# A change to a kernel

A Trainium2 kernel in raw Bass. Each change is traced through the code before it is run; then its result is given, and at the end why.

## The inputs

From the reference program:

~~~python
D_MODEL = 1024
BATCH = 1
SEQ = 2048
DEPTH = 1
CHUNK = 64
D_MIX = D_MODEL
ATTN_WIDTH = D_MIX // 2
HEAD_DIM = 64
N_HEADS = ATTN_WIDTH // HEAD_DIM
N_KV_HEADS = 2
GQA_GROUP = N_HEADS // N_KV_HEADS
WINDOW = 128
WINDOW_CHUNKS = WINDOW // CHUNK
ROPE_THETA = 500000.0
ROPE_DIM = HEAD_DIM // 4
POOL_WIDTH = D_MIX - ATTN_WIDTH
POOL_WINDOWS = (2, 4, 8, 16)
POOL_GROUP = POOL_WIDTH // len(POOL_WINDOWS)
KV_WIDTH = N_KV_HEADS * HEAD_DIM
IN_COLS = ATTN_WIDTH + 2 * KV_WIDTH + POOL_WIDTH
N_EXPERTS = 128
EXPERT_DIM = 256
TOP_K = 8
N_EXPERT_GROUPS = 8
TOPK_GROUPS = 4
ROUTED_SCALE = 2.5
SHARED_DIM = EXPERT_DIM
EXPERT_BLOCK = 128
EPS = 1e-6
N_MOD = 6
kernel_name = "hybrid_swa_sink_pool_moe_adaln_block"
_drawn_inputs = setup_inputs
def setup_inputs(seed: int = 0) -> dict:
    key = jax.random.key(seed)
    ks = jax.random.split(key, 24)
    nrm = lambda k, shape, s: jax.random.normal(k, shape, jnp.float32) * s
    L, D, E, F = DEPTH, D_MODEL, N_EXPERTS, EXPERT_DIM
    x = nrm(ks[0], (BATCH, SEQ, D), 1.0)
    c = nrm(ks[1], (BATCH, D), 1.0)
    offs = jax.random.randint(ks[2], (BATCH, 1), 0, 4096, dtype=jnp.int32)
    positions = (offs + jnp.arange(SEQ, dtype=jnp.int32)[None, :]).astype(jnp.int32)
    return {
        "x": x,
        "c": c,
        "positions": positions,
        "ada_w": nrm(ks[3], (L, D, N_MOD * D), 0.5 * D ** -0.5),
        "ada_b": nrm(ks[4], (L, N_MOD * D), 0.02),
        "norm1_g": 1.0 + nrm(ks[5], (L, D), 0.02),
        "w_in": nrm(ks[6], (L, D, IN_COLS), D ** -0.5),
        "attn_sinks": nrm(ks[7], (L, N_HEADS), 0.5),
        "pool_w": nrm(ks[8], (L, len(POOL_WINDOWS), POOL_GROUP, POOL_GROUP), POOL_GROUP ** -0.5),
        "pool_scale": 1.0 + nrm(ks[9], (L, POOL_WIDTH), 0.1),
        "w_out": nrm(ks[10], (L, D_MIX, D), D_MIX ** -0.5),
        "norm2_g": 1.0 + nrm(ks[11], (L, D), 0.02),
        "w_router": nrm(ks[12], (L, D, E), D ** -0.5),
        "router_bias": nrm(ks[13], (L, E), 0.01),
        "w_gate_e": nrm(ks[14], (L, E, D, F), D ** -0.5),
        "w_up_e": nrm(ks[15], (L, E, D, F), D ** -0.5),
        "w_down_e": nrm(ks[16], (L, E, F, D), F ** -0.5),
        "w_sh_gate": nrm(ks[17], (L, D, SHARED_DIM), D ** -0.5),
        "w_sh_up": nrm(ks[18], (L, D, SHARED_DIM), D ** -0.5),
        "w_sh_down": nrm(ks[19], (L, SHARED_DIM, D), SHARED_DIM ** -0.5),
        "final_g": 1.0 + nrm(ks[20], (D,), 0.02),
    }
def setup_inputs(seed=0):
    import zlib
    import numpy as np
    out = dict(_drawn_inputs(seed))
    spreads = {}
    factors = {'norm1_g': 3.485, 'attn_sinks': 200.0, 'final_g': 26.835}
    for name, (base, spread) in spreads.items():
        noise = np.random.default_rng([zlib.crc32(name.encode()), seed]).standard_normal(out[name].shape)
        drawn = base * np.exp(spread * noise) if base else spread * noise
        out[name] = __import__('jax').numpy.asarray(drawn.astype(out[name].dtype))
    for name, factor in factors.items():
        out[name] = (out[name] * factor).astype(out[name].dtype)
    return out
~~~

## The kernel

This version passes the check below. Parts that the changes do not touch are left out, as marked.

~~~python
import concourse.bass as bass
from concourse import mybir
from contextlib import ExitStack
import numpy as np
P = 128
T = 2048
D = 1024
KD = D // P
NT = T // P
HD = 64
NH = 8
QW = NH * HD
# ... lines 13 to 18 left out
E = 128
F = 256
TOPK = 8
NG = 8
GE = E // NG
TOPG = 4
ROUTED_SCALE = 2.5
# ... lines 26 to 37 stand in the diff
AT = {}
_n = 0
for _k, _w in COLS.items():
    AT[_k] = (_n, _w)
    _n += _w
NCONST = _n
def constants():
    c = np.zeros((P, NCONST), np.float32)
    def put(name, a):
        at, w = AT[name]
# ... lines 48 to 75 left out
    def link(self, ins):
        ins.then_inc(self.sem, 1)
        self.n += 1
        self.wait()
# ... lines 80 to 84 left out
def build(nc, A, out):
    f32, i32, u32, bf16 = mybir.dt.float32, mybir.dt.int32, mybir.dt.uint32, mybir.dt.bfloat16
    ALU, ACT, AX = mybir.AluOpType, mybir.ActivationFunctionType, mybir.AxisListType
    ctx = ExitStack()
    ctx.enter_context(nc.allow_non_contiguous_dma(reason="a few small vectors, columns of 4 bytes"))
    with ctx:
        def sb(name, shape, dt=f32):
            return ctx.enter_context(nc.sbuf_tensor(name, shape, dt))
        def sem(name):
            return ctx.enter_context(nc.semaphore(name))
        h2_tab = nc.dram_tensor("h2_tab", [T + P, D], f32).ap()
# ... lines 96 to 113 stand in the diff
        rbias = sb("rbias", [P, E])
# ... lines 115 to 121 stand in the diff
            a = S[:, cut[0]:cut[0] + n]
            cut[0] += n
            if len(shape) == 2:
                a = a.rearrange("p (a b) -> p a b", a=shape[0])
            return a
        xin = take(D)
        xn = take(D)
        xT = take(KD, P)
        xres = take(D)
        x1 = xres
        h2 = take(D)
# ... lines 133 to 147 left out
        accs = take(D)
        sq = take(D // 2).bitcast(bf16)
        oh = take(TOPK * P // 2).bitcast(bf16).rearrange("p (a b) -> p a b", a=TOPK)
        tmp = take(TOPK, P)
        tmpf = tmp.rearrange("p a b -> p (a b)")
        ropeA = take(NH + 2, ROT)
        ropeB = take(NH + 2, ROT)
        scores = take(E)
        choice = take(E)
        repl = take(E)
        base = take(E)
        rk = take(E)
        sg = take(F)
        small = take(64)
        assert cut[0] <= 17280, cut
        NSTRIP = 3
# ... lines 164 to 166 left out
        gains = S[:, 1024:3072].rearrange("p (a n) -> p a n", a=2)
# ... lines 168 to 171 left out
        ssq1, v1, l1, y1, t1, r1 = (col(n) for n in range(6))
        ssq2, v2, l2, y2, t2, r2 = (col(n) for n in range(6, 12))
        smax, sden, sexp, sinv = (col(16 + 8 * n, 8) for n in range(4))
        m8g = col(48, 64)
        gs, gm8, gif, gm, gneg, m8, eif, s8 = (col(112 + 8 * n, 8) for n in range(8))
        wsum, winv = col(176), col(177)
        posf = col(184, 8)
        gsel = small[:, 0:NG * TOPG].rearrange("p (a b) -> p a b", a=NG)
        gi = sb("gi", [P, 8], u32)
        ei = sb("ei", [P, 8], u32)
        posi = sb("posi", [P, 8], i32)
# ... lines 183 to 192 stand in the diff
        B = [PB[:, n, :] for n in range(8)]
        names = """c_wt c_cst c_pos c_ada0 c_ada1 c_ada2 c_win c_small c_vec c_rest settled z_pool z_fill z_rec z_dve
            p_mod p_xT p_sc p_rk p_proj p_bd p_h2T p_PT p_rt p_gu p_pv p_py p_hsT p_qkT p_dn p_wo
            a_c a_trig a_xT a_exp a_qk a_u a_h2T a_PT a_rt a_eg a_v a_aT a_hsT a_qkT a_acc a_sq1 a_y1 a_sq2 a_y2 a_ch
# ... lines 197 to 203 stand in the diff
            if isinstance(val, int) and val <= 0:
                return
            eng.wait_ge(s[name], val)
        def settle(eng):
            eng.sem_inc(s["settled"], 1)
        def ok(j):
            return not isinstance(j, int) or 0 <= j < NT
        def tiles(eng, step, chain=None, per_tile=0):
# ... lines 212 to 215 left out
            with eng.Fori(2, 14) as i:
                if chain:
                    chain.base, chain.n = eng.snap(i * per_tile + (n0 - 2 * per_tile)), 0
                step(i)
                if chain:
                    assert chain.n == per_tile, ("per tile", chain.n)
            if chain:
                chain.base, chain.n = 0, n0 + 12 * per_tile
            for i in range(14, 18):
# ... lines 225 to 236 stand in the diff
        def _(sp):
            sp.dma_start(cst[:, :], A["consts"]).then_inc(s["c_cst"], 16)
            sp.dma_start(smallc[:, 0:KD], A["c"][0, :].rearrange("(k p) -> p k", p=P)).then_inc(s["c_vec"], 16)
            sp.dma_start(sinkb[:, :], A["attn_sinks"][0:1, :].to_broadcast([P, NH])).then_inc(s["c_pos"], 16)
            sp.dma_start(pos_i[:, :], A["positions"][0, :].rearrange("(t p) -> p t", p=P)).then_inc(s["c_pos"], 16)
            ada_w = A["ada_w"][0].rearrange("(k p) n -> p k n", p=P)
            def strip(m):
                n = m % NSTRIP
                sp.dma_start(ada[n], ada_w[:, :, 512 * m:512 * (m + 1)]).then_inc(s[f"c_ada{n}"], 16)
                sp.dma_start(adab[n], A["ada_b"][0:1, 512 * m:512 * (m + 1)].to_broadcast([P, 512])).then_inc(s[f"c_ada{n}"], 16)
            for m in range(NSTRIP):
                strip(m)
            sp.dma_start(gains[:, 0, :], A["norm1_g"][0:1, :].to_broadcast([P, D])).then_inc(s["c_small"], 16)
            sp.dma_start(gains[:, 1, :], A["norm2_g"][0:1, :].to_broadcast([P, D])).then_inc(s["c_small"], 16)
# ... lines 251 to 255 left out
            sp.dma_start(h2_tab[T:T + P, :], zeros).then_inc(s["st_h2"], 16)
            for m in range(NSTRIP, 12):
                W8(sp, "v_mod", m - NSTRIP + 1)
                strip(m)
                if m == 5:
                    sp.dma_start(w_in, A["w_in"][0].rearrange("(k p) n -> p k n", p=P)).then_inc(s["c_win"], 16)
# ... lines 262 to 264 left out
            sp.dma_start(xin, A["x"][0][0:P, :]).then_inc(s["s_xin"], 16)
# ... lines 266 to 269 left out
            sp.dma_start(poolw[:, :, :], A["pool_w"][0].rearrange("g c d -> c g d")).then_inc(s["c_wt"], 16)
            sp.dma_start(pscale[:, :], A["pool_scale"][0, :].rearrange("(g d) -> d g", d=P)).then_inc(s["c_wt"], 16)
            gu = w_sh[:, 0:4096].rearrange("p (k a n) -> p k a n", k=KD, a=2)
            sp.dma_start(gu[:, :, 0, :], A["w_sh_gate"][0].rearrange("(k p) n -> p k n", p=P)).then_inc(s["c_rest"], 16)
            sp.dma_start(gu[:, :, 1, :], A["w_sh_up"][0].rearrange("(k p) n -> p k n", p=P)).then_inc(s["c_rest"], 16)
            sp.dma_start(w_sh[:, 4096:6144].rearrange("p (k n) -> p k n", k=2),
                         A["w_sh_down"][0].rearrange("(k p) n -> p k n", p=P)).then_inc(s["c_rest"], 16)
            sp.dma_start(w_rt, A["w_router"][0].rearrange("(k p) n -> p k n", p=P)).then_inc(s["c_rest"], 16)
            sp.dma_start(rbias[:, :], A["router_bias"][0:1, :].to_broadcast([P, E])).then_inc(s["c_rest"], 16)
            def step(i):
                if ok(i + 2) and not (isinstance(i, int) and i == -2):
                    W8(sp, "v_xn", i + 2)
                    sp.dma_start(xin, rows(A["x"][0], i + 2)).then_inc(s["s_xin"], 16)
                if ok(i - 1):
                    W8(sp, "v_x1", i)
                    sp.dma_start(rows(x1_tab, i - 1), x1).then_inc(s["st_x1"], 16)
                if ok(i - 1):
                    W8(sp, "v_h2", i)
                    sp.dma_start(rows(h2_tab, i - 1), h2).then_inc(s["st_h2"], 16)
                if ok(i):
                    W8(sp, "st_x1", 16 * i)
                    sp.dma_start(xres, rows(A["x"][0], i)).then_inc(s["s_xres"], 16)
                if ok(i - 1):
                    W8(sp, "a_acc", i)
                    sp.dma_start(rows(acc_tab, i - 1), accs).then_inc(s["st_acc"], 16)
            tiles(sp, step)
# ... lines 296 to 338 stand in the diff
                sp.dma_start(fa[n], rows(acc_tab, t)).then_inc(s[f"f_in{n}"], 16)
            def pair(q, more):
                for n in range(2):
                    if more:
                        sp.wait_ge(s["f_sum"], q * 2 + n + 1)
                        f_load(q * 2 + n + 2, n)
                for n in range(2):
                    sp.wait_ge(s["f_out"], q * 2 + n + 1)
                    sp.dma_start(rows(out, q * 2 + n), fo[n]).then_inc(s[f"f_st{n}"], 16)
# ... lines 348 to 353 left out
            sp.wait_ge(s["f_st0"], 16 * (NT // 2))
            sp.wait_ge(s["f_st1"], 16 * (NT // 2))
        @block.gpsimd
        def _(g):
            v = pad_rec.rearrange("p (a b c) -> p a b c", b=P, c=2)
            g.iota(v[:, :, :, 0], pattern=[[0, T // P // 2], [1, P]], base=PAD, channel_multiplier=0).then_inc(s["z_rec"], 1)
# ... lines 360 to 363 left out
            for n in range(2):
                at = T + n * (P // 2)
                g.dma_start(acc_tab[at:at + P // 2, :], zeros[0:P // 2, :]).then_inc(s["added"], 16)
            def step(i):
                if ok(i - 2):
                    W8(g, "v_recs", i - 1)
                    settle(g)
                    for j in range(TOPK):
                        g.indirect_dma_start(rec_tab, bass.IndirectOffsetOnAxis(ap=posi[:, j:j + 1], axis=0),
                                             recs[:, j, :].bitcast(i32), None).then_inc(s["st_rec"], 16)
# ... lines 374 to 382 left out
            def load_rec(b, slot):
                off = g.value_load(tab[0:1, bass.ds(b + 1, 1)] if not isinstance(b, int) else tab[0:1, b + 1:b + 2],
                                   min_val=0, max_val=E * T - P)
# ... lines 386 to 413 left out
        def _(act):
# ... lines 415 to 421 left out
            def step(i):
# ... lines 423 to 453 left out
                if ok(i - 1):
# ... lines 455 to 458 left out
                    A_(sg, B[7][:, 0:F], ACT.Exp, scale=-1.0).then_inc(s["a_eg"], 1)
                if ok(i):
                    W8(act, "p_pv", i + 1)
                    A_(mixT[:, 0:4, :], B[0].rearrange("p (a b) -> p a b", a=4), ACT.Copy).then_inc(s["a_aT"], 1)
                if ok(i + 1):
# ... lines 464 to 466 left out
                    A_(vC, B[5][:, P:2 * P], ACT.Copy).then_inc(s["a_v"], 1)
                if ok(i - 1):
                    W8(act, "p_hsT", i)
                    A_(hsT, B[2][:, 0:F].rearrange("p (a b) -> p a b", a=2), ACT.Copy).then_inc(s["a_hsT"], 1)
                if ok(i + 1):
# ... lines 472 to 476 left out
                    A_(kb[:, 0:HD], B[7][:, 0:HD], ACT.Copy).then_inc(s["a_qkT"], 1)
                if ok(i - 1):
# ... lines 479 to 481 left out
                    A_(accs[:, 512:1024], B[3], ACT.Copy).then_inc(s["a_acc"], 1)
                if ok(i + 2):
                    W8(act, "s_xin", 16 * i + 48)
                    ch.link(A_(sq, xin, ACT.Square, accum_out=ssq1))
                    act.sem_inc(s["a_sq1"], 1)
                    W8(act, "v_v1", i + 3)
                    ch.link(A_(l1, v1, ACT.Ln))
                    A_(y1, l1, ACT.Exp, scale=-0.5).then_inc(s["a_y1"], 1)
            act.wait_ge(s["v_wo"], 1)
            tiles(act, step, ch, ACT_PER_TILE)
# ... lines 492 to 515 stand in the diff
                    ss, vv, ll, yy = fcols[n][:4]
                    act.wait_ge(s["f_sum"], q * 2 + n + 1)
                    A_(sq, fo[n], ACT.Square, accum_out=ss).then_inc(s["f_sq"], 1)
                    act.wait_ge(s["f_v"], q * 2 + n + 1)
                    A_(ll, vv, ACT.Ln).then_inc(s["f_ln"], 1)
                    act.wait_ge(s["f_ln"], q * 2 + n + 1)
                    A_(yy, ll, ACT.Exp, scale=-0.5).then_inc(s["f_y"], 1)
            with act.Fori(0, NT // 2) as q:
                pair(q)
        @block.vector
        def _(v):
# ... lines 527 to 535 left out
            V.tensor_copy(cb, smallc[:, 8:16].unsqueeze(2).to_broadcast([P, KD, P])).then_inc(s["v_cb"], 1)
# ... lines 537 to 556 left out
            V.tensor_copy(tri16, C("tri")).then_inc(s["v_c16"], 1)
            V.memset(ones16, 1.0).then_inc(s["v_c16"], 1)
            V.tensor_copy(toki[:, :], C("tok"))
            v.wait_ge(s["a_trig"], 1)
            link(V.tensor_scalar(trig[:, 1, :, 0:8], trig[:, 1, :, 0:8], -1.0, None, ALU.mult))
            dst = [B1, A1, G1, B2, A2, G2]
            for m in range(12):
                v.wait_ge(s["p_mod"], m + 1)
                v.wait_ge(s[f"c_ada{m % NSTRIP}"], 32 * (m // NSTRIP + 1))
                h = (m % 2) * 512
# ... lines 567 to 574 stand in the diff
            V.memset(uP, 0.0)
            V.memset(vE, 0.0)
            V.memset(kb, 0.0)
            link(V.tensor_copy(base, C("base")))
            v.sem_inc(s["v_wo"], 1)
            def rstd(ssq, vv, y, t, r, ready, got, n):
                W8(v, ready[0], n)
                V.tensor_scalar(vv, ssq, 1.0 / D, EPS, ALU.mult, ALU.add).then_inc(s[ready[1]], 1)
# ... lines 583 to 592 left out
            def step(i):
                if ok(i - 1):
# ... lines 595 to 598 left out
                    V.tensor_tensor(x1, tmpf, xres, ALU.add).then_inc(s["v_x1"], 1)
                if ok(i):
# ... lines 601 to 603 left out
                    if isinstance(i, int) and i == 0:
                        link(V.memset(sc[0:HD, :, HD:P], NEG))
                    link(V.tensor_reduce(smax, sc, AX.X, ALU.max))
                    link(V.tensor_tensor(smax, smax, sinkb[:, :], ALU.max))
                    V.tensor_tensor(sexp, sinkb[:, :], smax, ALU.subtract)
                    V.tensor_tensor(sc, sc, smax.unsqueeze(2).to_broadcast([P, NH, P]), ALU.subtract).then_inc(s["v_sub"], 1)
                if ok(i - 1):
                    rstd(ssq2, v2, y2, t2, r2, ("a_sq2", "v_v2"), "a_y2", i)
# ... lines 612 to 619 stand in the diff
                    link(V.tensor_tensor(sden, sden, sexp, ALU.add))
                    link(V.reciprocal(sinv, sden))
                    V.tensor_tensor(sc, sc, sinv.unsqueeze(2).to_broadcast([P, NH, P]), ALU.mult).then_inc(s["v_P"], 1)
                if ok(i - 2):
                    W8(v, "p_rk", i - 1)
                    link(V.tensor_tensor(rk, B[6][:, 0:E], base, ALU.add))
                    V.tensor_tensor(base, base, B[6][:, E:2 * E], ALU.add).then_inc(s["v_rank"], 1)
                    W8(v, "st_rec", 128 * (i - 2))
                    link(V.tensor_tensor(tmp, oh, rk.unsqueeze(1).to_broadcast([P, TOPK, E]), ALU.mult))
                    link(V.tensor_reduce(posf, tmp, AX.X, ALU.add))
# ... lines 630 to 632 left out
                    V.tensor_copy(recs[:, :, 0].bitcast(i32), tk.to_broadcast([P, TOPK])).then_inc(s["v_recs"], 1)
                if ok(i + 1):
# ... lines 635 to 641 left out
                    V.tensor_tensor(qk[:, :, 0:ROT], ropeA, ropeB, ALU.add).then_inc(s["v_rope"], 1)
# ... lines 643 to 647 left out
                if ok(i - 1):
                    W8(v, "a_eg", i)
                    silu_up(sg, B[7][:, 0:F])
                    V.tensor_tensor(hs, sg, B[7][:, F:2 * F], ALU.mult).then_inc(s["v_hs"], 1)
                if ok(i):
                    W8(v, "p_py", i + 1)
                    W8(v, "c_wt", 80)
                    for g_ in range(NPG):
                        last = V.tensor_scalar(mixT[:, 4 + g_, :], B[1][:, g_ * P:(g_ + 1) * P], pscale[:, g_:g_ + 1], None, ALU.mult)
                    last.then_inc(s["v_yT"], 1)
                if ok(i - 1):
# ... lines 659 to 664 left out
                    for g_ in range(NG):
                        last = V.max(m8g[:, 8 * g_:8 * g_ + 8], choice[:, GE * g_:GE * (g_ + 1)])
# ... lines 667 to 688 left out
                    V.tensor_tensor(mask16, choice, repl, ALU.not_equal).then_inc(s["v_c16"], 1)
                    link(V.tensor_copy(eif, ei[:, :]))
                    link(V.tensor_tensor(oh, C("iota").unsqueeze(1).to_broadcast([P, TOPK, E]),
                                         eif.unsqueeze(2).to_broadcast([P, TOPK, E]), ALU.is_equal))
                    link(V.tensor_tensor(tmp, oh, scores.unsqueeze(1).to_broadcast([P, TOPK, E]), ALU.mult))
                    link(V.tensor_reduce(s8, tmp, AX.X, ALU.add))
                    link(V.tensor_reduce(wsum, s8, AX.X, ALU.add))
                    link(V.reciprocal(winv, wsum))
                    link(V.tensor_scalar(s8, s8, winv, ROUTED_SCALE, ALU.mult, ALU.mult))
                    v.sem_inc(s["v_mask"], 1)
# ... lines 699 to 706 stand in the diff
            v.wait_ge(s["e_nb"], 1)
            link(V.tensor_copy(wsum, B[6][:, 0:1]))
# ... lines 709 to 752 stand in the diff
                for n in range(2):
                    t = q * 2 + n
                    ss, vv, ll, yy, tt, rr = fcols[n]
                    v.wait_ge(s[f"f_in{n}"], 32 * q + 32)
                    fch.link(V.tensor_tensor(fa[n], fa[n], G2[:, :], ALU.mult))
                    W8(v, f"f_st{n}", 16 * q)
                    V.tensor_tensor(fo[n], fa[n], fx[n], ALU.add).then_inc(s["f_sum"], 1)
                    v.wait_ge(s["f_sq"], t + 1)
                    V.tensor_scalar(vv, ss, 1.0 / D, EPS, ALU.mult, ALU.add).then_inc(s["f_v"], 1)
                for n in range(2):
                    t = q * 2 + n
                    ss, vv, ll, yy, tt, rr = fcols[n]
                    v.wait_ge(s["f_y"], t + 1)
                    v.wait_ge(s["f_v"], t + 1)
                    fch.link(V.tensor_tensor(tt, yy, yy, ALU.mult))
                    fch.link(V.tensor_tensor(tt, tt, vv, ALU.mult))
# ... lines 769 to 775 stand in the diff
                fch.base, fch.n = v.snap(q * per_pair), 0
                pair(q)
        @block.tensor
        def _(pe):
            mm, tr = nc.tensor.matmul, nc.tensor.transpose
            pe.wait_ge(s["v_cb"], 1)
            for m in range(12):
                pe.wait_ge(s[f"c_ada{m % NSTRIP}"], 32 * (m // NSTRIP + 1))
                W8(pe, "v_mod", m - 1)
                for k in range(KD):
                    last = mm(B[m % 2], cb[:, k, :], ada[m % NSTRIP][:, k, :], start=(k == 0), stop=(k == KD - 1))
                last.then_inc(s["p_mod"], 1)
            def transposes(banks, src, name):
                for k in range(KD):
                    last = tr(B[banks[k // 4]][:, (k % 4) * P:(k % 4 + 1) * P], src[:, k * P:(k + 1) * P], ident)
                last.then_inc(s[name], 1)
            def down(banks, lhsT, w, at, name):
                for n in range(2):
                    for k in range(2):
                        last = mm(B[banks[n]], lhsT[:, k, :], w(at + k * D + n * 512), start=(k == 0), stop=(k == 1))
                last.then_inc(s[name], 1)
            shw = lambda at: w_sh[:, at:at + 512]
            def step(i):
# ... lines 799 to 802 left out
                if ok(i):
                    W8(pe, "a_qkT", i + 1)
                    settle(pe)
                    for h in range(NH):
                        g_, j = h // 4, h % 4
                        rs = slice(HD * g_, HD * g_ + HD)
                        for c in range(2):
                            last = mm(B[g_][c * HD:(c + 1) * HD, j * P:(j + 1) * P], qT[rs, j, c * HD:(c + 1) * HD],
# ... lines 811 to 818 left out
                if ok(i + 1):
                    W8(pe, "a_xT", i + 2)
                    W8(pe, "v_x1", i)
                    for n, w in ((0, 512), (1, 512), (2, 256)):
                        if n == 2:
                            W8(pe, "v_rank", i - 1)
                        for k in range(KD):
                            last = mm(B[4 + n][:, 0:w], xT[:, k, :], w_in[:, k, n * 512:n * 512 + w], start=(k == 0), stop=(k == KD - 1))
                    last.then_inc(s["p_proj"], 1)
                if ok(i):
                    W8(pe, "a_u", i + 1)
                    bd = C("band0") if isinstance(i, int) and i == 0 else C("band")
                    for g_ in range(NPG):
                        cs = slice(g_ * P, (g_ + 1) * P)
                        mm(B[7][:, cs], uC[:, cs], bd[:, cs], start=True, stop=False)
                        last = mm(B[7][:, cs], uP[:, cs], C("bandp")[:, cs], start=False, stop=True)
# ... lines 835 to 838 left out
                if ok(i):
                    W8(pe, "v_P", i + 1)
                    for h in range(NH):
                        last = tr(B[h // 4][:, (h % 4) * P:(h % 4 + 1) * P], sc[:, h, :], ident)
                    last.then_inc(s["p_PT"], 1)
                if ok(i - 1):
# ... lines 845 to 849 left out
                    for k in range(KD):
                        last = mm(B[6][:, 0:E], h2T[:, k, :], w_rt[:, k, :], start=(k == 0), stop=(k == KD - 1))
# ... lines 852 to 854 left out
                    for k in range(KD):
                        last = mm(B[7], h2T[:, k, :], shw(k * 512), start=(k == 0), stop=(k == KD - 1))
                    last.then_inc(s["p_gu"], 1)
                if ok(i):
# ... lines 859 to 863 left out
                    O = B[0].rearrange("p (a b) -> p a b", a=4)
                    for g_ in range(2):
                        for c, vv in ((0, vE), (1, vC)):
                            last = mm(O[g_ * HD:(g_ + 1) * HD, :, c * HD:(c + 1) * HD], vv[:, g_ * HD:(g_ + 1) * HD],
                                      PT[:, 4 * g_:4 * g_ + 4, c * HD:(c + 1) * HD], start=True, stop=True)
                    last.then_inc(s["p_pv"], 1)
                    for g_ in range(NPG):
                        last = mm(B[1][:, g_ * P:(g_ + 1) * P], poolw[:, g_, :], mx[:, g_, :], start=True, stop=True)
                    last.then_inc(s["p_py"], 1)
                if ok(i - 1):
                    W8(pe, "v_hs", i)
                    for k in range(2):
                        last = tr(B[2][:, k * P:(k + 1) * P], hs[:, k * P:(k + 1) * P], ident)
                    last.then_inc(s["p_hsT"], 1)
                if ok(i + 1):
# ... lines 879 to 883 left out
                    last = tr(B[7][:, 0:P], qkf[:, 4 * P:5 * P], ident)
                    last.then_inc(s["p_qkT"], 1)
# ... lines 886 to 888 left out
                if ok(i):
# ... lines 890 to 895 left out
                    for n in range(2):
                        for k in range(KD):
                            last = mm(B[4 + n], mixT[:, k, :], w_out[:, k, n * 512:(n + 1) * 512], start=(k == 0), stop=(k == KD - 1))
                    last.then_inc(s["p_wo"], 1)
            pe.wait_ge(s["v_wo"], 1)
            pe.wait_ge(s["c_win"], 16)
            tiles(pe, step)
# ... lines 903 to 936 stand in the diff
                        last.then_inc(s["hT_tr"], 1)
_INS = ["x", "c", "positions", "ada_w", "ada_b", "norm1_g", "w_in", "attn_sinks", "pool_w", "pool_scale", "w_out",
        "norm2_g", "w_router", "router_bias", "w_gate_e", "w_up_e", "w_down_e", "w_sh_gate", "w_sh_up", "w_sh_down",
        "final_g"]
# ... lines 941 to 955 left out
~~~

## The check

Each version is built for the chip and then run in the instruction-level simulator with its race detector on. The run must end, and the outputs must be finite and agree with the reference within bounds. A version can fail by a data race, a semaphore race, a deadlock, NaN or inf, wrong values, a read of memory that it has not written, or a refusal by the build. The simulator fills memory that was never written with NaN and refuses most reads of bytes that still belong to an earlier tile.

## Change 1, to the kernel above

~~~diff
--- before.py
+++ after.py
@@ -26,12 +26,15 @@
 EPS = 1e-6
 PAD = T
 EW = 6144
-SLOTS = 4
+SLOTS = 2
 UNROLL = 8
 AHEAD = 4
 ACT_PER_TILE = 7
 DVE_PER_TILE = 46
 TAB = 3 * P
+NTABS = 10
+GUW = 4096
+PIECE = 1024
 NEG = -1e30
 COLS = dict(ident=P, band0=NPG * P, band=NPG * P, bandp=NPG * P, tri=P, cum=P, iota=P, base=P,
             blk=3, k128=16, ebase=1, inv=ROT, iotag=NG, tok=NT)
@@ -96,18 +99,22 @@
         x1_tab = nc.dram_tensor("x1_tab", [T, D], f32).ap()
         acc_tab = nc.dram_tensor("acc_tab", [T + P, D], f32).ap()
         rec_tab = nc.dram_tensor("rec_tab", [E * T, 2], i32).ap()
-        row_tab = nc.dram_tensor("row_tab", [TAB], i32).ap()
+        row_tab = nc.dram_tensor("row_tab", [NTABS * P], i32).ap()
         cst = sb("cst", [P, NCONST])
         def C(name):
             at, w = AT[name]
             return cst[:, at:at + w]
         ident = C("ident")
-        W = sb("W", [P, 25600])
+        f32r = mybir.dt.float32r
+        arena = sb("arena", [P, 48000])
+        arena_at = nc.sbuf_base - 4 * 48000
+        W = arena[:, 0:25600]
         w_in = W[:, 0:KD * IN].rearrange("p (k n) -> p k n", k=KD)
         w_out = W[:, 10240:18432].rearrange("p (k n) -> p k n", k=KD)
         w_sh = W[:, 18432:24576]
         w_rt = W[:, 24576:25600].rearrange("p (k n) -> p k n", k=KD)
-        A1, B1, A2, B2, G1, G2 = (sb(n, [P, D]) for n in ("A1", "B1", "A2", "B2", "G1", "G2"))
+        A1, B1, A2, B2, G1 = (arena[:, 42880 + n * D:42880 + (n + 1) * D] for n in range(5))
+        G2 = sb("G2", [P, D])
         poolw = sb("poolw", [P, NPG, P])
         pscale = sb("pscale", [P, NPG])
         sinkb = sb("sinkb", [P, NH])
@@ -115,7 +122,7 @@
         trig = sb("trig", [P, 2, NT, ROT])
         c16 = sb("c16", [P, 3, P], bf16)
         tri16, ones16, mask16 = c16[:, 0, :], c16[:, 1, :], c16[:, 2, :]
-        S = sb("S", [P, 17280])
+        S = arena[:, 25600:42880]
         cut = [0]
         def take(*shape):
             n = int(np.prod(shape))
@@ -183,10 +190,9 @@
         recs = sb("recs", [P, TOPK, 2])
         toki = sb("toki", [P, NT], i32)
         pos_i = sb("pos_i", [P, NT], i32)
-        offi = sb("offi", [P, 3], i32)
-        tab = S[0:1, 8192:8192 + TAB + E].bitcast(i32)
-        thr = S[0:1, 8704:8704 + 2 * E]
-        nblk_i = sb("nblk_i", [1, 1], i32)
+        offi = sb("offi", [P, NTABS], i32)
+        tab = cst[0:1, AT["band0"][0]:AT["band0"][0] + NTABS * P].bitcast(i32)
+        nblk_i = sb("nblk_i", [1, 2], i32)
         rec = sb("rec", [P, UNROLL, 2], i32)
         recf = rec[:, :, :].bitcast(f32)
         PB = ctx.enter_context(nc.psum_tensor("PB", [P, 8, 512], f32))
@@ -197,7 +203,7 @@
             v_c v_cb v_mod v_trig v_wo v_x1 v_sub v_v1 v_v2 v_h2 v_P v_rank v_recs v_rope v_mx v_PT v_hs v_yT v_mask v_xn v_ch v_c16
             s_xin s_xres st_x1 st_h2 st_acc st_rec
             e_cnt e_nb e_cum e_off e_tab e_row e_thr
-            w_d0 w_d1 w_d2 w_d3 w_loaded down_done rec_ld xg_r0 xg_r1 xg_r2 xg_r3 xg_used gu_done eg_done h_ready hT_tr hT_sb xgT_a xgT_v y_done y_a y_v added
+            w_d0 w_d1 w_loaded a_hi v_spg v_spd rec_ld xg_r0 xg_r1 xg_r2 xg_r3 xg_used gu_done eg_done h_ready hT_tr hT_a hT_sb xgT_a xgT_v y_done y_a y_v added
             f_in0 f_in1 f_sum f_sq f_v f_ln f_y f_out f_st0 f_st1 f_g f_go f_ch""".split()
         s = {n: sem(n) for n in names}
         def W8(eng, name, val):
@@ -225,12 +231,23 @@
                 step(i)
         def rows(table, i):
             return table[bass.ds(i * P, P), :]
-        xg = [S[:, n * D:(n + 1) * D] for n in range(AHEAD)]
-        xgT = S[:, 4096:5120].rearrange("p (k n) -> p k n", k=KD)
-        ys = [S[:, 5120 + n * D:6144 + n * D] for n in range(2)]
-        hb, hbT = S[:, 7168:7424], S[:, 7424:7680].rearrange("p (a b) -> p a b", a=2)
-        eg = S[:, 7680:7936]
-        fx, fa, fo = [xin, xn], [xres, tmpf], [h2, accs]
+        def over(name, width, at, dt=f32):
+            return nc.alloc_sbuf_tensor_at(name, [P, width], dt, offset=arena_at + 4 * at)
+        RAW = arena[:, 0:SLOTS * EW]
+        WS = over("WS", 2 * SLOTS * EW, SLOTS * EW, f32r)
+        WSf = WS[:, :].bitcast(f32)
+        xg = [arena[:, 36864 + n * D:36864 + (n + 1) * D] for n in range(AHEAD)]
+        XR = over("XR", 2 * D, 40960, f32r)
+        xh, xl = (XR[:, n * D:(n + 1) * D].rearrange("p (k n) -> p k n", k=KD) for n in range(2))
+        xhf = XR[:, 0:D].bitcast(f32).rearrange("p (k n) -> p k n", k=KD)
+        ys = [arena[:, 43008 + n * D:43008 + (n + 1) * D] for n in range(2)]
+        HR = over("HR", 512, 45056, f32r)
+        hh, hl = (HR[:, n * F:(n + 1) * F].rearrange("p (k n) -> p k n", k=2) for n in range(2))
+        hhf = HR[:, 0:F].bitcast(f32).rearrange("p (k n) -> p k n", k=2)
+        hb = arena[:, 45568:45824]
+        eg = arena[:, 45824:46080]
+        FG = arena[:, 46080:47104]
+        fx, fa, fo = [xg[0], xg[1]], [xg[2], xg[3]], ys
         fcols = [(ssq1, v1, l1, y1, t1, r1), (ssq2, v2, l2, y2, t2, r2)]
         block = ctx.enter_context(nc.Block())
         @block.sync
@@ -296,43 +313,37 @@
             sp.wait_ge(s["e_off"], 1)
             sp.dma_start(row_tab.rearrange("(a p) -> p a", p=P), offi[:, :]).then_inc(s["e_row"], 16)
             sp.wait_ge(s["e_row"], 16)
-            sp.dma_start(tab[0:1, 0:TAB], row_tab.rearrange("(a n) -> a n", a=1)).then_inc(s["e_tab"], 16)
-            sp.wait_ge(s["e_thr"], 1)
-            def load_expert(e, slot):
-                at = slot * EW
-                guv = W[:, at:at + 4096].rearrange("p (k a n) -> p k a n", k=KD, a=2)
-                sp.dma_start(guv[:, :, 0, :], A["w_gate_e"][0, e].rearrange("(k p) n -> p k n", p=P)).then_inc(s[f"w_d{slot}"], 16)
-                sp.dma_start(guv[:, :, 1, :], A["w_up_e"][0, e].rearrange("(k p) n -> p k n", p=P)).then_inc(s[f"w_d{slot}"], 16)
-                sp.dma_start(W[:, at + 4096:at + EW].rearrange("p (k n) -> p k n", k=2),
-                             A["w_down_e"][0, e].rearrange("(k p) n -> p k n", p=P)).then_inc(s[f"w_d{slot}"], 16)
+            sp.dma_start(tab, row_tab.rearrange("(a n) -> a n", a=1)).then_inc(s["e_tab"], 16)
+            sp.wait_ge(s["e_tab"], 16)
+            sp.wait_ge(s["p_dn"], NT)
+            nload = sp.value_load(nblk_i[0:1, 1:2], min_val=TOPK, max_val=E)
             def dyn(name, e):
                 return A[name][0, bass.ds(e, 1)].rearrange("a (k p) n -> p (a k) n", p=P)
-            def load_dyn(e, slot):
+            def load(m, slot):
+                e = sp.value_load(tab[0:1, bass.ds(m + 9 * P, 1)] if not isinstance(m, int) else tab[0:1, 9 * P + m:9 * P + m + 1],
+                                  min_val=0, max_val=E - 1)
                 at = slot * EW
-                guv = W[:, at:at + 4096].rearrange("p (k a n) -> p k a n", k=KD, a=2)
+                guv = RAW[:, at:at + GUW].rearrange("p (k a n) -> p k a n", k=KD, a=2)
                 sp.dma_start(guv[:, :, 0, :], dyn("w_gate_e", e)).then_inc(s[f"w_d{slot}"], 16)
                 sp.dma_start(guv[:, :, 1, :], dyn("w_up_e", e)).then_inc(s[f"w_d{slot}"], 16)
-                sp.dma_start(W[:, at + 4096:at + EW].rearrange("p (k n) -> p k n", k=2),
+                sp.dma_start(RAW[:, at + GUW:at + EW].rearrange("p (k n) -> p k n", k=2),
                              dyn("w_down_e", e)).then_inc(s[f"w_d{slot}"], 16)
-            sp.wait_ge(s["p_dn"], NT)
-            for e in range(SLOTS):
-                load_expert(e, e)
-                if e:
-                    sp.wait_ge(s[f"w_d{e - 1}"], 48)
-                    sp.sem_inc(s["w_loaded"], 1)
+            load(0, 0)
+            load(1, 1)
+            sp.wait_ge(s["w_d0"], 48)
+            sp.sem_inc(s["w_loaded"], 1)
             with sp.Fori(1, E // SLOTS) as q:
                 for n in range(SLOTS):
-                    need = sp.value_load(tab[0:1, bass.ds(q * SLOTS + (TAB + n - SLOTS), 1)], min_val=1, max_val=512)
-                    sp.wait_ge(s["y_v"], need)
-                    load_dyn(q * SLOTS + n, n)
-                    if n:
-                        sp.wait_ge(s[f"w_d{n - 1}"], 48 * q + 48)
-                    else:
-                        sp.wait_ge(s[f"w_d{SLOTS - 1}"], 48 * q)
-                    sp.sem_inc(s["w_loaded"], 1)
-            sp.wait_ge(s[f"w_d{SLOTS - 1}"], 48 * (E // SLOTS))
+                    m = sp.snap(q * SLOTS + n)
+                    with sp.If(m < nload):
+                        sp.wait_ge(s["v_spd"], m - 1)
+                        load(m, n)
+                        sp.wait_ge(s[f"w_d{1 - n}"], q * 48 + 48 * n)
+                        sp.sem_inc(s["w_loaded"], 1)
+            sp.wait_ge(s["w_d0"], ((nload + 1) // 2) * 48)
+            sp.wait_ge(s["w_d1"], (nload // 2) * 48)
             sp.sem_inc(s["w_loaded"], 1)
-            sp.dma_start(B2[:, :], A["final_g"].rearrange("(a n) -> a n", a=1).to_broadcast([P, D])).then_inc(s["f_g"], 16)
+            sp.dma_start(FG, A["final_g"].rearrange("(a n) -> a n", a=1).to_broadcast([P, D])).then_inc(s["f_g"], 16)
             sp.wait_ge(s["f_go"], 1)
             def f_load(t, n):
                 sp.dma_start(fx[n], rows(x1_tab, t)).then_inc(s[f"f_in{n}"], 16)
@@ -492,24 +503,39 @@
             act.wait_ge(s["e_tab"], 16)
             act.wait_ge(s["e_thr"], 1)
             nblk = act.value_load(nblk_i[0:1, 0:1], min_val=1, max_val=255)
-            def xg_half():
-                A_(xgT[:, 0:4, :], B[2].rearrange("p (a b) -> p a b", a=4), ACT.Copy).then_inc(s["xgT_a"], 1)
-            act.sem_inc(s["hT_sb"], 1)
+            def upper(m, k):
+                r0, w0 = act.snap((m & 1) * EW + k * PIECE), act.snap((m & 1) * (2 * EW) + k * PIECE)
+                A_(WS[:, bass.ds(w0, PIECE)], RAW[:, bass.ds(r0, PIECE)], ACT.Copy).then_inc(s["a_hi"], 1)
+            def rows_upper():
+                for n in range(2):
+                    A_(xh[:, 4 * n:4 * n + 4, :], B[2 + n].rearrange("p (a b) -> p a b", a=4), ACT.Copy).then_inc(s["xgT_a"], 1)
+            act.wait_ge(s["w_loaded"], 1)
+            for k in range(6):
+                A_(WS[:, k * PIECE:(k + 1) * PIECE], RAW[:, k * PIECE:(k + 1) * PIECE], ACT.Copy).then_inc(s["a_hi"], 1)
             act.wait_ge(s["xg_used"], 1)
-            xg_half()
+            rows_upper()
             with act.Fori(0, 256 // UNROLL) as q:
                 for n in range(UNROLL):
                     b = act.snap(q * UNROLL + n)
                     with act.If(b < nblk + 1):
-                        act.wait_ge(s["gu_done"], b + 1)
+                        m = act.value_load(tab[0:1, bass.ds(b + (6 * P + 1), 1)], min_val=0, max_val=E)
+                        with act.If(m > 0):
+                            act.wait_ge(s["w_loaded"], m + 1)
+                            act.wait_ge(s["gu_done"], b + 1)
+                            for k in range(4):
+                                upper(m, k)
+                        act.wait_ge(s["gu_done"], b + 2)
                         A_(eg, B[7][:, 0:F], ACT.Silu).then_inc(s["eg_done"], 1)
                         act.wait_ge(s["xg_used"], b + 2)
-                        xg_half()
+                        rows_upper()
                         act.wait_ge(s["y_done"], b + 1)
                         act.wait_ge(s["added"], b * 16 + 16)
                         A_(ys[(n - 1) % 2][:, 0:512], B[4], ACT.Copy, scale=recf[:, (n - 1) % UNROLL, 1:2]).then_inc(s["y_a"], 1)
                         act.wait_ge(s["hT_tr"], b + 1)
-                        A_(hbT, B[6][:, 0:F].rearrange("p (a b) -> p a b", a=2), ACT.Copy).then_inc(s["hT_sb"], 1)
+                        A_(hh, B[6][:, 0:F].rearrange("p (a b) -> p a b", a=2), ACT.Copy).then_inc(s["hT_a"], 1)
+                        with act.If(m > 0):
+                            for k in range(4, 6):
+                                upper(m, k)
             act.wait_ge(s["f_go"], 1)
             def pair(q):
                 for n in range(2):
@@ -567,8 +593,8 @@
                 V.tensor_tensor(dst[m // 2][:, h:h + 512], B[m % 2], adab[m % NSTRIP], ALU.add).then_inc(s["v_mod"], 1)
             v.wait_ge(s["c_small"], 32)
             v.wait_ge(s["v_mod"], 12)
-            link(V.scalar_tensor_tensor(out=A1[:, :], in0=A1[:, :], scalar=1.0, in1=gains[:, 0, :], op0=ALU.add, op1=ALU.mult))
-            link(V.scalar_tensor_tensor(out=A2[:, :], in0=A2[:, :], scalar=1.0, in1=gains[:, 1, :], op0=ALU.add, op1=ALU.mult))
+            link(V.scalar_tensor_tensor(out=A1, in0=A1, scalar=1.0, in1=gains[:, 0, :], op0=ALU.add, op1=ALU.mult))
+            link(V.scalar_tensor_tensor(out=A2, in0=A2, scalar=1.0, in1=gains[:, 1, :], op0=ALU.add, op1=ALU.mult))
             v.wait_ge(s["z_fill"], 32)
             v.wait_ge(s["st_h2"], 16)
             v.wait_ge(s["added"], 32)
@@ -612,8 +638,8 @@
                     W8(v, "v_x1", i)
                     W8(v, "st_h2", 16 * i)
                     W8(v, "p_h2T", i - 1)
-                    link(V.scalar_tensor_tensor(out=h2, in0=x1, scalar=r2, in1=A2[:, :], op0=ALU.mult, op1=ALU.mult))
-                    V.tensor_tensor(h2, h2, B2[:, :], ALU.add).then_inc(s["v_h2"], 1)
+                    link(V.scalar_tensor_tensor(out=h2, in0=x1, scalar=r2, in1=A2, op0=ALU.mult, op1=ALU.mult))
+                    V.tensor_tensor(h2, h2, B2, ALU.add).then_inc(s["v_h2"], 1)
                 if ok(i):
                     W8(v, "a_exp", i + 1)
                     link(V.tensor_reduce(sden, sc, AX.X, ALU.add))
@@ -699,8 +725,8 @@
                 if ok(i + 2):
                     rstd(ssq1, v1, y1, t1, r1, ("a_sq1", "v_v1"), "a_y1", i + 3)
                     W8(v, "p_xT", i + 2)
-                    link(V.scalar_tensor_tensor(out=xn, in0=xin, scalar=r1, in1=A1[:, :], op0=ALU.mult, op1=ALU.mult))
-                    V.tensor_tensor(xn, xn, B1[:, :], ALU.add).then_inc(s["v_xn"], 1)
+                    link(V.scalar_tensor_tensor(out=xn, in0=xin, scalar=r1, in1=A1, op0=ALU.mult, op1=ALU.mult))
+                    V.tensor_tensor(xn, xn, B1, ALU.add).then_inc(s["v_xn"], 1)
             tiles(v, step, ch, DVE_PER_TILE)
             link(V.tensor_tensor(rk, base, C("base"), ALU.subtract))
             v.sem_inc(s["e_cnt"], 1)
@@ -709,44 +735,85 @@
             link(V.tensor_tensor(small[:, 0:16], wsum.to_broadcast([P, 16]), C("k128"), ALU.is_gt))
             link(V.tensor_reduce(winv, small[:, 0:16], AX.X, ALU.add))
             link(V.tensor_copy(scores, winv.to_broadcast([P, E])))
+            link(V.tensor_scalar(sg[:, 0:E], scores, 1.0, None, ALU.min))
             v.sem_inc(s["e_cnt"], 1)
             v.wait_ge(s["e_nb"], 2)
-            link(V.tensor_copy(choice, B[6][:, P:2 * P]))
-            V.tensor_copy(nblk_i[:, :], choice[0:1, E - 1:E])
-            link(V.tensor_scalar(thr[0:1, 0:E], choice[0:1, :], 0.0, 1.0, ALU.is_gt, ALU.add))
-            link(V.tensor_tensor(thr[0:1, E:2 * E], thr[0:1, 0:E], choice[0:1, :], ALU.add))
-            link(V.tensor_copy(tab[0:1, TAB:TAB + E], thr[0:1, E:2 * E]))
+            cumb, cumn = choice, sg[:, 0:E]
+            V.tensor_copy(cumb, B[6][:, P:2 * P])
+            link(V.tensor_copy(cumn, B[6][:, 2 * P:3 * P]))
+            V.tensor_copy(nblk_i[:, 0:1], cumb[0:1, E - 1:E])
+            V.tensor_copy(nblk_i[:, 1:2], cumn[0:1, E - 1:E])
             for n in range(3):
                 b = C("blk")[:, n:n + 1]
-                link(V.tensor_tensor(repl, choice, b.to_broadcast([P, E]), ALU.is_le))
+                link(V.tensor_tensor(repl, cumb, b.to_broadcast([P, E]), ALU.is_le))
                 V.tensor_reduce(gs[:, n:n + 1], repl, AX.X, ALU.add)
-                link(V.tensor_tensor(rk, repl, choice, ALU.mult))
+                V.tensor_tensor(sg[:, E:2 * E], repl, cumn, ALU.mult)
+                link(V.tensor_tensor(rk, repl, cumb, ALU.mult))
+                V.tensor_reduce(m8[:, n:n + 1], sg[:, E:2 * E], AX.X, ALU.max)
                 link(V.tensor_reduce(gm8[:, n:n + 1], rk, AX.X, ALU.max))
             link(V.tensor_tensor(gm[:, 0:3], C("blk"), gm8[:, 0:3], ALU.subtract))
-            link(V.tensor_scalar(gm[:, 0:3], gm[:, 0:3], float(P), None, ALU.mult))
-            link(V.scalar_tensor_tensor(out=gneg[:, 0:3], in0=gs[:, 0:3], scalar=float(T), in1=gm[:, 0:3], op0=ALU.mult, op1=ALU.add))
-            link(V.tensor_scalar(gneg[:, 0:3], gneg[:, 0:3], float(E * T - P), None, ALU.min))
-            V.tensor_copy(offi[:, :], gneg[:, 0:3]).then_inc(s["e_off"], 1)
-            V.memset(hbT, 0.0).then_inc(s["y_v"], 1)
-            v.wait_ge(s["y_v"], 1)
+            V.tensor_scalar(s8[:, 0:3], gm[:, 0:3], 0.0, None, ALU.is_equal)
+            link(V.tensor_scalar(gneg[:, 0:3], gm[:, 0:3], float(P), None, ALU.mult))
+            link(V.scalar_tensor_tensor(out=gneg[:, 0:3], in0=gs[:, 0:3], scalar=float(T), in1=gneg[:, 0:3], op0=ALU.mult, op1=ALU.add))
+            V.tensor_scalar(offi[:, 0:3], gneg[:, 0:3], float(E * T - P), None, ALU.min)
+            nl = cumn[:, E - 1:E]
+            link(V.tensor_scalar(eif[:, 0:3], m8[:, 0:3], 1.0, None, ALU.add))
+            link(V.tensor_tensor(posf[:, 0:3], eif[:, 0:3], nl.to_broadcast([P, 3]), ALU.is_lt))
+            link(V.tensor_tensor(posf[:, 0:3], posf[:, 0:3], s8[:, 0:3], ALU.mult))
+            V.tensor_tensor(offi[:, 6:9], posf[:, 0:3], eif[:, 0:3], ALU.mult)
+            link(V.tensor_scalar(eif[:, 4:5], nl, -1.0, None, ALU.add))
+            V.tensor_tensor(offi[:, 3:6], m8[:, 0:3], eif[:, 4:5].to_broadcast([P, 3]), ALU.min)
+            link(V.tensor_tensor(repl, cumn, C("tok")[:, 0:1].to_broadcast([P, E]), ALU.is_le))
+            link(V.tensor_reduce(gs[:, 4:5], repl, AX.X, ALU.add))
+            V.tensor_copy(offi[:, 9:10], gs[:, 4:5]).then_inc(s["e_off"], 1)
+            V.memset(HR[:, :], 0.0).then_inc(s["hT_sb"], 1)
+            v.wait_ge(s["hT_sb"], 1)
+            v.sem_inc(s["y_v"], 1)
             v.sem_inc(s["e_thr"], 1)
             v.wait_ge(s["e_tab"], 16)
             nblk = v.value_load(nblk_i[0:1, 0:1], min_val=1, max_val=255)
-            def xg_half():
-                V.tensor_copy(xgT[:, 4:8, :], B[3].rearrange("p (a b) -> p a b", a=4)).then_inc(s["xgT_v"], 1)
-            v.wait_ge(s["xg_used"], 1)
-            xg_half()
+            def lower(m, k, static=False):
+                if static:
+                    r0 = w0 = k * PIECE
+                    hi, lo, raw = WSf[:, w0:w0 + PIECE], WS[:, w0 + EW:w0 + EW + PIECE], RAW[:, r0:r0 + PIECE]
+                else:
+                    r0, w0 = v.snap((m & 1) * EW + k * PIECE), v.snap((m & 1) * (2 * EW) + k * PIECE)
+                    hi, lo, raw = WSf[:, bass.ds(w0, PIECE)], WS[:, bass.ds(w0 + EW, PIECE)], RAW[:, bass.ds(r0, PIECE)]
+                v.wait_ge(s["a_hi"], m * 6 + (k + 1))
+                return V.tensor_tensor(lo, raw, hi, ALU.subtract)
+            def rows_lower(count):
+                for n in range(2):
+                    v.wait_ge(s["xgT_a"], count * 2 + (n + 1))
+                    V.tensor_tensor(xl[:, 4 * n:4 * n + 4, :], B[2 + n].rearrange("p (a b) -> p a b", a=4),
+                                    xhf[:, 4 * n:4 * n + 4, :], ALU.subtract).then_inc(s["xgT_v"], 1)
+            for k in range(6):
+                last = lower(0, k, True)
+                if k == 3:
+                    last.then_inc(s["v_spg"], 1)
+            last.then_inc(s["v_spd"], 1)
+            rows_lower(0)
             with v.Fori(0, 256 // UNROLL) as q:
                 for n in range(UNROLL):
                     b = v.snap(q * UNROLL + n)
                     with v.If(b < nblk + 1):
+                        m = v.value_load(tab[0:1, bass.ds(b + (6 * P + 1), 1)], min_val=0, max_val=E)
+                        with v.If(m > 0):
+                            for k in range(4):
+                                last = lower(m, k)
+                            last.then_inc(s["v_spg"], 1)
                         v.wait_ge(s["eg_done"], b + 1)
                         V.tensor_tensor(hb, eg, B[7][:, F:2 * F], ALU.mult).then_inc(s["h_ready"], 1)
                         v.wait_ge(s["xg_used"], b + 2)
-                        xg_half()
+                        rows_lower(b + 1)
                         v.wait_ge(s["y_done"], b + 1)
                         v.wait_ge(s["added"], b * 16 + 16)
                         V.tensor_scalar(ys[(n - 1) % 2][:, 512:1024], B[5], recf[:, (n - 1) % UNROLL, 1:2], None, ALU.mult).then_inc(s["y_v"], 1)
+                        v.wait_ge(s["hT_a"], b + 1)
+                        V.tensor_tensor(hl, B[6][:, 0:F].rearrange("p (a b) -> p a b", a=2), hhf, ALU.subtract).then_inc(s["hT_sb"], 1)
+                        with v.If(m > 0):
+                            for k in range(4, 6):
+                                last = lower(m, k)
+                            last.then_inc(s["v_spd"], 1)
             v.wait_ge(s["f_g"], 16)
             fch = Chain(v, s["f_ch"])
             def pair(q):
@@ -769,7 +836,7 @@
                     fch.link(V.tensor_scalar(tt, tt, -0.5, 1.5, ALU.mult, ALU.add))
                     fch.link(V.tensor_tensor(rr, tt, yy, ALU.mult))
                     v.wait_ge(s["f_sum"], t + 1)
-                    V.scalar_tensor_tensor(out=fo[n], in0=fo[n], scalar=rr, in1=B2[:, :], op0=ALU.mult, op1=ALU.mult).then_inc(s["f_out"], 1)
+                    V.scalar_tensor_tensor(out=fo[n], in0=fo[n], scalar=rr, in1=FG, op0=ALU.mult, op1=ALU.mult).then_inc(s["f_out"], 1)
             pair(0)
             per_pair = fch.n
             with v.Fori(1, NT // 2) as q:
@@ -903,34 +970,42 @@
             pe.wait_ge(s["e_cnt"], 1)
             tr(B[6][:, 0:P], rk, ident).then_inc(s["e_nb"], 1)
             pe.wait_ge(s["e_cnt"], 2)
-            mm(B[6][:, P:2 * P], scores, C("cum"), start=True, stop=True).then_inc(s["e_nb"], 1)
+            mm(B[6][:, P:2 * P], scores, C("cum"), start=True, stop=True)
+            mm(B[6][:, 2 * P:3 * P], sg[:, 0:E], C("cum"), start=True, stop=True).then_inc(s["e_nb"], 1)
             pe.wait_ge(s["e_tab"], 16)
             pe.wait_ge(s["e_thr"], 1)
             nblk = pe.value_load(nblk_i[0:1, 0:1], min_val=1, max_val=255)
+            pe.sem_inc(s["gu_done"], 1)
             pe.wait_ge(s["a_acc"], NT)
             pe.wait_ge(s["xg_r0"], 16)
             transposes((2, 3), xg[0], "xg_used")
+            def parts(bank, hi, lo, w, K):
+                for k in range(K):
+                    mm(bank, hi[:, k, :], w(k, 0), start=(k == 0), stop=False)
+                    mm(bank, hi[:, k, :], w(k, EW), start=False, stop=False)
+                    last = mm(bank, lo[:, k, :], w(k, 0), start=False, stop=(k == K - 1))
+                return last
             with pe.Fori(0, 256 // UNROLL) as q:
                 for n in range(UNROLL):
                     b = pe.snap(q * UNROLL + n)
                     with pe.If(b < nblk + 1):
-                        off = pe.value_load(tab[0:1, bass.ds(b + 1, 1)], min_val=0, max_val=E * T - P)
-                        before = pe.value_load(tab[0:1, bass.ds(b, 1)], min_val=0, max_val=E * T - P)
-                        e = pe.snap(off // T)
-                        at = pe.snap((e & (SLOTS - 1)) * EW)
-                        pe.wait_ge(s["w_loaded"], e + 1)
-                        pe.wait_ge(s["xgT_a"], b + 1)
-                        pe.wait_ge(s["xgT_v"], b + 1)
-                        for k in range(KD):
-                            last = mm(B[7], xgT[:, k, :], W[:, bass.ds(at + k * 512, 512)], start=(k == 0), stop=(k == KD - 1))
-                        last.then_inc(s["gu_done"], 1)
+                        l0 = pe.value_load(tab[0:1, bass.ds(b + 3 * P, 1)], min_val=0, max_val=E - 1)
+                        l1 = pe.value_load(tab[0:1, bass.ds(b + (3 * P + 1), 1)], min_val=0, max_val=E - 1)
+                        at = pe.snap((l1 & 1) * (2 * EW))
+                        pe.wait_ge(s["v_spg"], l1 + 1)
+                        pe.wait_ge(s["xgT_a"], b * 2 + 2)
+                        pe.wait_ge(s["xgT_v"], b * 2 + 2)
+                        parts(B[7], xh, xl, lambda k, o: WS[:, bass.ds(at + (o + k * 512), 512)], KD).then_inc(s["gu_done"], 1)
                         m = n + 1
                         pe.wait_ge(s[f"xg_r{m % AHEAD}"], (q * (UNROLL // AHEAD) + (m // AHEAD + 1)) * 16)
                         transposes((2, 3), xg[m % AHEAD], "xg_used")
                         pe.wait_ge(s["y_v"], b + 1)
                         pe.wait_ge(s["hT_sb"], b + 1)
-                        at2 = pe.snap(((before // T) & (SLOTS - 1)) * EW)
-                        down((4, 5), hbT, lambda x: W[:, bass.ds(at2 + x, 512)], 4096, "y_done")
+                        pe.wait_ge(s["v_spd"], l0 + 1)
+                        at0 = pe.snap((l0 & 1) * (2 * EW))
+                        for c in range(2):
+                            last = parts(B[4 + c], hh, hl, lambda k, o: WS[:, bass.ds(at0 + (o + GUW + k * D + c * 512), 512)], 2)
+                        last.then_inc(s["y_done"], 1)
                         pe.wait_ge(s["h_ready"], b + 1)
                         for k in range(2):
                             last = tr(B[6][:, k * P:(k + 1) * P], hb[:, k * P:(k + 1) * P], ident)
~~~

### Trace

1. The hunks in order.
- Constants: SLOTS 4→2, plus NTABS, GUW and PIECE.
- Memory: one `arena` of 48000 words holds W (0:25600), S (25600:42880) and A1..G1 (42880:48000). G2 stays separate and `row_tab` grows.
- Tables: `offi` gets 10 columns, `tab` moves into `cst`, and `nblk_i` gets 2 words.
- Semaphores: w_d2, w_d3 and down_done go; a_hi, v_spg, v_spd and hT_a come.
- Expert-phase views: RAW, WS, xg, XR, ys, HR, hb, eg, FG. `fx, fa, fo` become xg[0:2], xg[2:4] and ys.
- SP: loads only non-empty experts.
- ACT: writes upper parts.
- Vector: builds tables and lower parts.
- PE: three products per tile, and a second cumulative matmul in B[6].

2. Space. Before: 25600 + 17280 + 6·1024 = 49024 words. After: 48000 + 1024 = 49024 words. `offi` adds 28 bytes and `nblk_i` 4. `tab` needs 1280 words; band0, band and bandp hold 1536, so ident, cum and tok survive. The write to `tab` follows `e_off`, which follows the last band matmul through e_nb. Closed.

3. Map of the expert phase, in arena words: RAW 0:12288, WS 12288:36864, xg[0] 36864:37888, xg[1] :38912, xg[2] :39936, xg[3] :40960, XR 40960:43008, ys 43008:45056, HR :45568, hb :45824, eg :46080, FG 46080:47104. These views are mutually disjoint. Several cover S scratch that may still be named later; step 9 returns to this.

4. Tables. `cumb` and `cumn` come from two matmuls with start=True in bank 6. Per the Trainium skill's PSUM page, the second clears bits, not data, so the first result stays. For a block inside expert 5 when expert 4 is empty, `gs` gives 5 and the max of `cumn` over finished experts gives the load index. At entry nblk+1 the mask gives gm=0, but m8+1 = nl+1 is not below nl, so m=0; `min` holds l at nl-1. The blk constant is left out, but `tab[b+1]` is used consistently for block b. Results used by the next instruction are linked; s8 and the offi columns have later links or the final `e_off` behind them.

5. SP loads. load(0) and load(1), then `w_d0` ≥ 48 gives w_loaded 1. At m=2: v_spd ≥ 1, load, w_d1 ≥ 48, w_loaded 2. At m=3: v_spd ≥ 2, load, w_d0 ≥ 96, w_loaded 3. With nload=128, m=127 gives 127 and the tail gives 128. With odd nload=9 the tail waits are 5·48 and 4·48, matching five and four loads. `v_spd` ≥ m-1 says load m-2 has been split, so the RAW slot is free.

6. Does splitting overwrite weights in use? At the first block b of load m-1, ACT waits `gu_done` ≥ b+1. The initial sem_inc makes that mean gate/up through block b-1 is complete, so load m-2 is finished there. Pieces 4 and 5 follow `y_done` ≥ b+1, the down product of block b-1. Vector follows through `a_hi` ≥ 6m+k+1. For b=0, m=1: w_loaded 2 needs only v_spd 1 from the static split, so no cycle forms.

7. Banks. Vector reads B[2] after xgT_a 2b+1 while ACT reads B[3]; for B[6], Vector waits `hT_a`. PE rewrites B[6] only after the next `hT_sb`. ACT's read of B[4] precedes its hT_a in queue order, which Vector's hT_sb covers. B[7] is rewritten only after xgT_v, behind the hb product. These close.

8. Final phase semaphores. `f_load` waits f_go. FG lies over B2 and G1, whose tile readers ended before e_off. The gpsimd waits that guard the gathers against the last `accs` store are left out, so nothing is concluded there.

9. What else does the final phase touch? ACT still runs `A_(sq, fo[n], ACT.Square, accum_out=ss)`, and `sq = take(D // 2).bitcast(bf16)` is in S. Where is it now? From the end, after sq: oh 512, tmp 1024, ropes 2·160, five of 128 (640), sg 256, small 64, totalling 2816. If the cut reaches the asserted 17280, sq is S 13952:14464, arena 39552:40064. That covers the last 384 words of xg[2] and the first 128 of xg[3], now fa[0] and fa[1].

10. Does the unseen part of the cut matter? The omitted takes are not all shown. Their upper bound is 17280 − 4352 − 5120 = 7808 words. Shapes visible in use include h2T 1024, sc 1024, PT 1024, mixT 1024, uC and uP 512 each, qk 640, qT 512, hs 256, hsT 256, mx 512, vC and vE 128 each and kb 256: 7808. To clear xg[0], sq would have to end by arena 36864, 3200 words lower. The visible buffers do not allow that, so sq lies in fx or fa, most likely across both fa tiles. The old fa tiles were `xres, tmpf`, fo were `h2, accs` and fx `xin, xn`, all separate takes from sq. The diff neither moves nor renames sq.

11. Run pair 0. SP's initial loads put t=0 and t=1 into fa[0] and fa[1]. Vector waits f_in0 32, forms fo[0], f_sum=1. ACT waits only `f_sum` ≥ 1, then writes sq. SP also waits f_sum ≥ 1, then issues `f_load(2, 0)`, which writes fa[0]. Both follow the same increment and neither waits for the other: ACT's write of 39552:39936 is unordered with the DMA write of those words. For fa[1], ACT has no wait on f_in1, so its write to 39936:40064 is also unordered with the load of tile 1. Should the load land first, Vector, which waits `f_sq` before n=1, multiplies bf16 squares as accumulator data. Were sq lower, in xg[1]/xg[2], the same argument meets fx[1] and fa[0].

12. Weighing. The weight pipeline, tables and bank handoffs close as printed. The fault is the leftover `sq` scratch under the relocated final tiles. The missing order exists on every schedule, so the race detector should stop on it before the wrong output values are compared. The remaining doubt is the omitted takes and the omitted gpsimd waits. The forecast is a data race in the final normalisation, between ACT's Square output and the SP loads of fa/fx.

Verdict before the run: it fails with a data race (chance of passing: 7 in 100).

### Result

The version was refused by the build.

~~~text
AssertionError: memset: ap has dtype dt.float32r, which MEMSET cannot write (the compiler back end fails NEFF generation with NCC_IXCG864, an ISA check); memset a float32 bitcast of the access pattern instead, ap.bitcast(dt.float32), which fills it with the constant's float32 bits (a float32r matmul truncates the low 12 mantissa bits of whatever the tile holds)
  line 1028, in kernel: build(nc, aps, o)
  line 551, in build: @block.vector
  line 769, in _: V.memset(HR[:, :], 0.0).then_inc(s["hT_sb"], 1)
~~~

## Trying a fix

The message names `V.memset(HR[:, :], 0.0)` at line 769: MEMSET cannot write dt.float32r. The change declares `HR` through `over("HR", 512, 45056, f32r)` and adds this memset, replacing one on float32 `hbT`, so the build stops there. No trace step saw it. The repair must zero the same 512 words under a writable type; a float32 bitcast does so and keeps `HR` float32r for the matmuls. No other printed memset targets `WS`, `XR` or `HR`. A second fault, steps 9 to 11 of the trace, is mended with it: the final `ACT.Square` writes `sq`, likely inside `fa`, unordered with `f_load`. It needs 512 words outside the final tiles; `hb` and `eg`, 45568:46080, are exactly that and are finished by then.

~~~diff
--- before.py
+++ after.py
@@ -248,4 +248,5 @@
         eg = arena[:, 45824:46080]
         FG = arena[:, 46080:47104]
+        fsq = arena[:, 45568:46080].bitcast(bf16)
         fx, fa, fo = [xg[0], xg[1]], [xg[2], xg[3]], ys
         fcols = [(ssq1, v1, l1, y1, t1, r1), (ssq2, v2, l2, y2, t2, r2)]
@@ -542,5 +543,5 @@
                     ss, vv, ll, yy = fcols[n][:4]
                     act.wait_ge(s["f_sum"], q * 2 + n + 1)
-                    A_(sq, fo[n], ACT.Square, accum_out=ss).then_inc(s["f_sq"], 1)
+                    A_(fsq, fo[n], ACT.Square, accum_out=ss).then_inc(s["f_sq"], 1)
                     act.wait_ge(s["f_v"], q * 2 + n + 1)
                     A_(ll, vv, ACT.Ln).then_inc(s["f_ln"], 1)
@@ -767,5 +768,5 @@
             link(V.tensor_reduce(gs[:, 4:5], repl, AX.X, ALU.add))
             V.tensor_copy(offi[:, 9:10], gs[:, 4:5]).then_inc(s["e_off"], 1)
-            V.memset(HR[:, :], 0.0).then_inc(s["hT_sb"], 1)
+            V.memset(HR[:, :].bitcast(f32), 0.0).then_inc(s["hT_sb"], 1)
             v.wait_ge(s["hT_sb"], 1)
             v.sem_inc(s["y_v"], 1)
~~~

The bitcast gives MEMSET float32 zeros, and `fsq` lies clear of `fx`, `fa`, `fo` and `FG`. ACT's `hT_tr` wait covers PE's last read of `hb`; `f_sum` covers Vector's reads of `eg`. No semaphore count or space total changes. The remaining risk is what the refusal hid: float32r outputs elsewhere, registers in the nested conditionals, and the left-out gpsimd waits, since the gathers into `xg[1]` and `xg[2]` now likely cover `accs`. A pass is somewhat more likely than not. Chance of passing: 55 in 100.

The patched version was refused by the build.

~~~text
DOES NOT COMPILE: (TensorTensor: I-3672)Source Kernel "kernel:"File "kernel.py",line 784 [INTERNAL_ERROR] [NCC_IBIR228] State buffer allocation failed: total size of tensors that need to be allocated in state buffer to execute I-3672 exceeds state buffer per-partition capacity.
Total accessed bytes per partition: 290312
Tensor details:
arena: 192000 Bytes per Partition and total of: 24576000 Bytes in SB
WS_49: 98304 Bytes per Partition and total of: 12582912 Bytes in SB
WS_49: 98304 Bytes per Partition and total of: 12582912 Bytes in SB
SB partition size: 229376
[cut]
~~~

### A second try, on top of the first

The first fault is gone: the build passes the memset and refuses another thing it hid. Line 784, one lower after the added `fsq` line, is `return V.tensor_tensor(lo, raw, hi, ALU.subtract)`. There `raw` is a slice of `arena`, 48000 words or 192000 bytes, while `lo` and `hi` lie in `WS`, 24576 words or 98304 bytes. The verifier adds whole tensors, not addresses: with `WS` once that is 290304 of the stated 290312 bytes, against 229376. The message is cut. `RAW = arena[:, 0:SLOTS * EW]` sets it off, here and in `upper`. The raw words need their own placed tensor at offset 0, 12288 words or 49152 bytes. One definition serves loads, copies and subtractions, and leaves `arena` whole for its many tile-phase views.

~~~diff
--- before.py
+++ after.py
@@ -234,5 +234,5 @@
         def over(name, width, at, dt=f32):
             return nc.alloc_sbuf_tensor_at(name, [P, width], dt, offset=arena_at + 4 * at)
-        RAW = arena[:, 0:SLOTS * EW]
+        RAW = over("RAW", SLOTS * EW, 0)
         WS = over("WS", 2 * SLOTS * EW, SLOTS * EW, f32r)
         WSf = WS[:, :].bitcast(f32)
~~~

`RAW` and `WS` together count 147456 bytes, below 229376. Addresses and access patterns stay the same, and no new space is taken. Other printed instructions mix `arena` only with small tensors: with `XR` the sum is 200192. The PE products read `WS` with `XR` or `HR`, without `arena`. What remains is untested running: the overlay's order against the tile phase, the left-out gpsimd waits around `accs`, and float32r handling later in the build. A pass is likelier than not. Chance of passing: 62 in 100.

The patched version passed the check.

The pass confirms both dtype and capacity repairs, without a chip run. The patched version cures the faults for the check and keeps the split weight pipeline; it gives up only `RAW` as a view of `arena`. The second forecast's "access patterns stay the same" is false: a partition row is now 12288 words, not 48000, though addresses hold. Its sum of 200192 bytes for `arena` with `XR` belongs to no printed instruction: `xh` and `xl` are filled from PSUM, and no printed instruction names both tensors. The `fsq` line was never tested alone, and its need rests on left-out takes.

## Why change 1 failed

MEMSET cannot write float32r; the rule comes from the build message. Before change 1 the cleared buffer was `hbT`, a plain float32 view of `S`, and that dtype protected it. Clearing through the bitcast leaves the same zeros: zero has no mantissa bits to truncate, and `hh` and `hl` stay float32r.

The second rule comes from the second message. For one instruction the build sums the full sizes of the distinct tensors accessed, even where placed tensors overlap in address, and holds the sum to one partition's capacity. Before the change the weights were slices of one tensor, `W`, and no printed instruction joined it to a large overlay. An own tensor for `RAW` changes what is counted, not where the words lie.

On a chip. The build refuses this version, so no program exists and nothing reaches a chip.

The trace in hindsight. Step 3 listed `HR :45568` only as an address range and dropped the `f32r` in its declaration. No step visited the memset. Setting the two beside each other would have raised the question of a legal destination dtype, though the rule itself is in the message.

Step 2 totalled the space as 49024 words and step 3 checked that the views are disjoint. Neither asks how large a tensor each instruction names, and the second refusal turned on that.

Step 12 put a data race first, but a build refusal precedes any race check. The race of steps 9 to 11 was never run. The arithmetic holds: 2816 trailing words give `sq` at 39552:40064 if the cut is full. The order holds too, since ACT's Square and SP's `f_load` both follow `f_sum` with no wait between them. The patched version does not have it: Square writes `fsq`, arena 45568:46080, clear of `fx`, `fa`, `fo` and `FG`.

To carry over. When a change retypes a buffer to float32r, check every instruction that writes it, initialising memsets included, for whether it may write that dtype, before any ordering question. When it lays tensors over one another, add up the whole sizes of the distinct tensors that each instruction names, and hold the sum to one partition's capacity.
